# A change to a kernel

A Trainium2 kernel in raw Bass. Each change is traced through the code before it is run; then its result is given, and at the end why.

## The inputs

From the reference program:

~~~python
D_MODEL = 1024
BATCH = 1
SEQ = 256
DEPTH = 2
N_A = DEPTH // 2
N_B = DEPTH - N_A
HEAD_DIM = 64
CHUNK = 128
N_SG = 12
SG_WIDTH = N_SG * HEAD_DIM
DIL_PAIRS = ((128, 1), (512, 4), (2048, 16))
HEADS_PER_DIL = 4
N_DIL_HEADS = HEADS_PER_DIL * len(DIL_PAIRS)
DIL_Q_WIDTH = N_DIL_HEADS * HEAD_DIM
DIL_OUT_WIDTH = HEADS_PER_DIL * HEAD_DIM
N_MEM = 256
MEM_HEADS = 4
MEM_WIDTH = MEM_HEADS * HEAD_DIM
N_EXPERTS = 16
N_EXPERT_GROUPS = 4
EXPERTS_PER_GROUP = N_EXPERTS // N_EXPERT_GROUPS
TOP_K = 2
D_EXPERT = 1024
MOE_BLOCK = 128
ALPHA = (2 * DEPTH) ** 0.25
BETA = (8 * DEPTH) ** -0.25
LN_EPS = 1e-5
ATT_SCALE = 1.0 / math.sqrt(HEAD_DIM)
RET_HEADS = 8
RET_DK = 64
RET_DV = 128
RET_CHUNK = 128
RET_THETA = 10000.0
DSA_HEADS = 8
DSA_DIM = 64
ROT_DIM = DSA_DIM // 4
ROPE_THETA = 500000.0
IDX_HEADS = 4
IDX_DIM = 64
TOPK_MAX = 256
Q_BLOCK = 128
RWKV_HEADS = 8
RWKV_DIM = 64
DECAY_LORA = 64
AAA_LORA = 64
GATE_LORA = 128
RWKV_GN_EPS = 64e-5
D_FF = 2816
RMS_EPS = 1e-6
def setup_inputs(seed=0):
    out = dict(first_inputs(seed))
    for name, value in second_inputs(seed + 1).items():
        if name != "x":
            out[name + "_2"] = value
    return out
def setup_inputs(seed=0):
    import zlib
    import numpy as np
    out = dict(_drawn_inputs(seed))
    spreads = {}
    factors = {'sg_ln_g': 7.659,
     'sg_ln_b': 3.231,
     'norm_ffa_2': 2.7,
     'rwkv_w2_2': 8.0,
     'rwkv_a0_2': 2.848,
     'rwkv_k_k_2': 26.378,
     'rwkv_k_a_2': 5.21,
     'rwkv_ln_w_2': 16.819,
     'rwkv_ln_b_2': 23.986,
     'norm_ffb_2': 4.198,
     'norm_final_2': 22.842}
    for name, (base, spread) in spreads.items():
        noise = np.random.default_rng([zlib.crc32(name.encode()), seed]).standard_normal(out[name].shape)
        drawn = base * np.exp(spread * noise) if base else spread * noise
        out[name] = __import__('jax').numpy.asarray(drawn.astype(out[name].dtype))
    for name, factor in factors.items():
        out[name] = (out[name] * factor).astype(out[name].dtype)
    return out
~~~

## The kernel

This version passes the check below. Parts that the changes do not touch are left out, as marked.

~~~python
from contextlib import ExitStack
import math
import numpy as np
import concourse.bass as bass
from concourse import mybir
F32 = mybir.dt.float32
F32R = mybir.dt.float32r
I32 = mybir.dt.int32
ALU = mybir.AluOpType
ACT = mybir.ActivationFunctionType
AX = mybir.AxisListType
P = 128
D = 1024
KC = D // P
SEQ = 256
T = SEQ // P
LAYERS = 2
HD = 64
SG = 768
N_SG = SG // HD
# ... lines 21 to 23 left out
MEM_HEADS, MEM_W = 4, 256
EXPERTS, GROUPS = 16, 4
CAP = 64
PAIRS = EXPERTS // 2
D_FF = 2816
RH, RDV = 8, 128
# ... lines 30 to 40 left out
MARK = 3e38
# ... lines 42 to 47 stand in the diff
DQ, DKV, DKI = 3072, 3584, 3840
# ... lines 49 to 57 left out
PV_N = _n
# ... lines 59 to 76 stand in the diff
    f = np.float32
    i = np.arange(P)
    s, t = i[:, None], i[None, :]
    one = {}
# ... lines 81 to 92 left out
    two = {}
# ... lines 94 to 131 left out
        self.semaphore, self.step, self.n, self.base = semaphore, step, start, 0
# ... lines 133 to 135 left out
    def next(self, k=1):
        self.n += k
        return self.value(self.n)
    def peek(self):
        return self.value(self.n + 1)
class Ring:
    def __init__(self, size):
        self.size, self.n, self.rounds = size, 0, 0
    def take(self):
        place, turn = self.n % self.size, self.n // self.size
        self.n += 1
        return place, turn
    def value(self, turn, step=1):
        v = turn * step
        return v if isinstance(self.rounds, int) and self.rounds == 0 else self.rounds * step + v
def build(nc, a, out, regions=("A", "moe0", "B", "moe1", "two"), layers_two=LAYERS):
    (c1_at, _), (c2_at, _) = constants()
    NC = max(max(v[1] for v in c1_at.values()), max(v[1] for v in c2_at.values()))
    with ExitStack() as ctx:
        def sb(name, shape, dt=F32):
            return ctx.enter_context(nc.sbuf_tensor(name, shape, dt))
        def sem(name):
            return ctx.enter_context(nc.semaphore(name))
# ... lines 159 to 163 left out
        ring, ring_parts = sb_twice("weight_ring", [P, SLOTS, 2048])
        X = sb("x_tok", [P, T, D])
        XT, XH = sb_twice("x_chan", [P, KC, SEQ])
        H, H_parts = sb_twice("h_tok", [P, T, D])
# ... lines 168 to 171 left out
        ps = ctx.enter_context(nc.psum_tensor("psum", [P, 8, 512], F32))
        def view(at, *shape, of=W):
            size = int(np.prod(shape))
            assert at + size <= ARENA, (at, shape)
            v = of[:, at:at + size]
            if len(shape) == 2:
                v = v.rearrange("p (a b) -> p a b", b=shape[1])
            elif len(shape) == 3:
                v = v.rearrange("p (a b c) -> p a b c", b=shape[1], c=shape[2])
            elif len(shape) == 4:
                v = v.rearrange("p (a b c d) -> p a b c d", b=shape[1], c=shape[2], d=shape[3])
            return v
# ... lines 184 to 190 left out
        def tab(at, name, *shape):
            lo, hi = at[name]
            v = C[:, lo:hi]
            if shape:
# ... lines 195 to 209 stand in the diff
        s_aj = sem("sum_job_used")
        s_result = sem("result_in_x")
        s_nb = sem("passes_known")
# ... lines 213 to 218 stand in the diff
        block = ctx.enter_context(nc.Block())
        class Engine:
            def __init__(self, eng, name):
                self.e, self.name = eng, name
                self.jobs, self.pieces = Ring(SLOTS), Ring(BANKS)
                self.c = {k: Counter(s) for k, s in
                          (("acc", s_acc_full), ("accf", s_acc_free), ("v2p", s_v2p), ("a2p", s_a2p),
                           ("v2a", s_v2a), ("a2v", s_a2v), ("nb", s_nb), ("aj", s_aj),
                           ("hi", s_hi), ("split", s_split),
# ... lines 228 to 240 stand in the diff
            def measure(v):
                return v.n
            def enter(self, tag, *indices):
# ... lines 244 to 251 left out
                steps = TURN.setdefault(tag, {})
# ... lines 253 to 276 left out
            def fold(self, turns, per, old):
                if isinstance(turns, int) and isinstance(old, int):
# ... lines 279 to 285 stand in the diff
                return self.jobs.value((self.jobs.n - 1) // self.jobs.size + 1, 16)
            def high(self, in_h=False):
# ... lines 288 to 290 left out
                before = self.in_high.get(buf)
                self.in_high[buf] = self.jobs.n
                return buf, before
            def skip(self, k=1):
                self.pieces.n += k
# ... lines 296 to 301 left out
            def read_out(self, n):
                return self.pieces.value(n // BANKS + 2)
        class Tensor(Engine):
            def pad(self):
                while self.pieces.n % BANKS:
                    b = self.take()
                    self.e.wait_ge(s_free[b], self.emptied())
# ... lines 309 to 316 stand in the diff
                b = self.take()
                self.e.wait_ge(s_free[b], self.emptied())
                for lo, src, rows, cols in blocks:
                    last = nc.tensor.transpose(ps[0:cols, b, lo:lo + rows], src, ident[0:rows, 0:rows])
                last.then_inc(s_full[b], 1)
                return b
            def to_channels(self, src, n_chunks):
# ... lines 324 to 330 stand in the diff
                b = self.take()
                self.e.wait_ge(s_free[b], self.emptied())
                width = width or n
                w = ring[:, slot, :kc * width].rearrange("p (k n) -> p k n", n=width)
                for t in range(T):
# ... lines 336 to 341 stand in the diff
                slot = self.job()
                self.e.wait_ge(s_slot[slot], self.landed())
                b = self.take()
                self.e.wait_ge(s_free[b], self.emptied())
                w = ring[:, slot, :].rearrange("p (k n) -> p k n", n=BLK)
                for j in range(2):
                    for k in range(KC):
                        last = self.mm(ps[:, b, j * SEQ:(j + 1) * SEQ], w[:, k, j * P:(j + 1) * P],
                                       act[:, k, :], start=(k == 0), stop=(k == KC - 1))
# ... lines 351 to 373 stand in the diff
            def empty(self, jobs):
                for _ in range(jobs):
                    s, r = self.jobs.take()
                    self.e.wait_ge(s_used, self.in_use())
                    self.e.sem_inc(s_slot[s], 16)
            def pad(self):
                self.empty(-self.jobs.n % self.jobs.size)
        class Relay(Engine):
            def freed(self, jobs=1, pieces=1):
                for _ in range(pieces):
                    b, r = self.pieces.take()
                self.e.wait_ge(s_full[b], self.pieces.value(r + 1))
                self.jobs.n += jobs
                self.e.sem_inc(s_used, jobs)
            def pad(self):
                while self.pieces.n % BANKS:
                    self.pieces.n += 1
                k = -self.jobs.n % self.jobs.size
                if k:
                    b, r = (self.pieces.n - 1) % BANKS, (self.pieces.n - 1) // BANKS
                    self.e.wait_ge(s_full[b], self.pieces.value(r + 1))
                    self.jobs.n += k
                    self.e.sem_inc(s_used, k)
        class Lanes(Engine):
            def other_jobs(self, k):
                self.jobs.n += k
            def sync(self):
                self.e.drain()
            def pad(self, owner=False):
                while self.pieces.n % BANKS:
                    if owner:
                        b = self.take()
                        self.e.wait_ge(s_full[b], self.filled())
                        self.e.nop().then_inc(s_free[b], 1)
                    else:
                        self.skip()
                while self.jobs.n % self.jobs.size:
                    self.jobs.n += 1
        small = sb("small", [P, 1152])
        tiny_at = [0]
        def tiny(*shape):
            size = int(np.prod(shape))
            lo = tiny_at[0]
# ... lines 417 to 424 left out
# ... lines 425 to 431 stand in the diff
        special = lay.at
        UG, SGW, SWT = lay(T, 2 * SG), lay(N_SG, P), lay(N_SG, P)
        lay = Layout(special)
# ... lines 435 to 440 stand in the diff
# ... lines 441 to 448 left out
        CNT = tiny(8)
        POS2, GT2 = tiny(T, 2), tiny(T, 2)
# ... lines 451 to 457 stand in the diff
            return ps[:, b, :].rearrange("p (t n) -> p t n", n=BLK)
        def rows_of(h):
            return slice((h % 2) * HD, (h % 2) * HD + HD)
        pe, v, s, g, sp = (Tensor(nc.tensor, "pe"), Lanes(nc.vector, "v"), Lanes(nc.scalar, "s"),
                           Relay(nc.gpsimd, "g"), Stream(nc.sync, "sp"))
        def copy_channels(en, mine, dst, n_chunks, gain=None):
            for i, c in enumerate(range(0, n_chunks, 2)):
# ... lines 465 to 470 left out
                for j in range(m):
                    src, o = ps[:, b, j * SEQ:(j + 1) * SEQ], dst[:, c + j, :]
# ... lines 473 to 477 left out
                    elif mine:
                        last = nc.vector.tensor_copy(o, src)
# ... lines 480 to 492 stand in the diff
# ... lines 493 to 499 left out
                more = bias(h)
# ... lines 501 to 513 left out
        def s_scores(heads, probs, bias=False):
# ... lines 515 to 539 left out
        def pe_values(heads, probs, val, out_head, first, final, bank0=4):
# ... lines 541 to 596 left out
        def s_load_gb(gain, bias, n):
            s.e.wait_ge(s_v2a, s.c["v2a"].next())
            for j, x in enumerate((gain, bias) if bias is not None else (gain,)):
                s.e.dma_start(GB[:, j, 0:n], x.partition_broadcast(P)).then_inc(s_load["gb"], 16)
# ... lines 601 to 613 stand in the diff
            en.e.wait_ge(s_full[b], en.filled())
            if en is s:
                nc.scalar.activation(dst, heads2(b), ACT.Copy).then_inc(s_free[b], 1)
            else:
                nc.vector.tensor_copy(dst, heads2(b)).then_inc(s_free[b], 1)
# ... lines 619 to 627 left out
        def pe_a():
# ... lines 629 to 632 left out
# ... lines 633 to 639 stand in the diff
                pe.gemm_tok(XT)
# ... lines 641 to 643 left out
            for i in range(N_SG // 4):
# ... lines 645 to 669 stand in the diff
            s.e.dma_start(X[:, :, :], a["x"].rearrange("(t p) n -> p t n", p=P)).then_inc(s_load["x"], 16)
            s.e.dma_start(C[:, P:a["tables1"].shape[1]], a["tables1"][:, P:]).then_inc(s_load["tables1"], 16)
# ... lines 672 to 684 stand in the diff
                nc.scalar.activation(UG[:, :, i * BLK:(i + 1) * BLK], heads2(b), ACT.Gelu).then_inc(s_free[b], 1)
            copy_piece(s, QM)
# ... lines 687 to 700 stand in the diff
# ... lines 701 to 717 left out
            v_norm(UG[:, :, SG:2 * SG], SG, LN_EPS, GB[:, 0, 0:SG], GB[:, 1, 0:SG]).then_inc(s_v2p, 1)
# ... lines 719 to 724 stand in the diff
# ... lines 725 to 739 left out
            v_norm(X, D, LN_EPS, GB[:, 0, :], GB[:, 1, :]).then_inc(s_v2p, 1)
# ... lines 741 to 764 stand in the diff
            for _ in range(7):
                pe.gemm_chan(XT)
            for n in range(4):
                pe.e.wait_ge(s_free[(pe.pieces.n - 1 - n) % BANKS], pe.read_out(pe.pieces.n - 1 - n))
            for heads in DTHIRDS:
# ... lines 770 to 787 stand in the diff
            for i, heads in enumerate(DTHIRDS):
# ... lines 789 to 796 left out
            s_values(MH)
# ... lines 798 to 805 stand in the diff
# ... lines 806 to 850 left out
# ... lines 851 to 857 stand in the diff
            for heads in DTHIRDS:
# ... lines 859 to 869 stand in the diff
            for c in (0, 512):
                sp.load(a["w_out_b"][:, c:c + 512], 4, 512)
        def passes(en):
            en.e.wait_ge(s_nb, en.c["nb"].next())
            return en.e.value_load(NPASS[0:1, 0:1], min_val=1, max_val=SEQ // CAP)
        def loops(en, l, body, after_pass=None):
            nb = passes(en)
# ... lines 877 to 882 left out
# ... lines 883 to 888 stand in the diff
# ... lines 889 to 905 left out
            before = tab(c1_at, "before")
            pe.mm(ps[:, b, 0:16], before, E01[:, 0, :], start=True, stop=True)
            pe.mm(ps[:, b, 16:32], ones_t, E01[:, 0, :], start=True, stop=False)
            pe.mm(ps[:, b, 16:32], before, E01[:, 1, :], start=False, stop=True)
# ... lines 910 to 919 stand in the diff
                for i in range(2):
                    b = pe.take()
                    pe.e.wait_ge(s_free[b], pe.emptied())
# ... lines 923 to 929 stand in the diff
                pe.e.wait_ge(s_free[(pe.pieces.n - 1) % BANKS], pe.read_out(pe.pieces.n - 1))
                pe.pad()
# ... lines 932 to 978 stand in the diff
# ... lines 979 to 983 left out
            pe.mm(ps[:, 7, 0:P], zeros, zeros, start=False, stop=True, skip_group_check=True).then_inc(s_acc_full, 1)
        def s_moe(l):
# ... lines 986 to 991 stand in the diff
                last = nc.scalar.activation(PR[:, t, :], LG[:, t, :], ACT.Exp, bias=NMX[:, 0, t:t + 1],
                                            accum_out=LSUM[:, 0, t:t + 1])
            last.then_inc(s_a2v, 1)
# ... lines 995 to 1001 stand in the diff
                b = s.take()
                s.e.wait_ge(s_full[b], s.filled())
                nc.scalar.activation(XG[:, 0:4, :].rearrange("p a b -> p (a b)"), ps[:, b, :], ACT.Copy).then_inc(s_free[b], 1)
# ... lines 1005 to 1019 left out
                s.pad()
# ... lines 1021 to 1026 stand in the diff
            nc.vector.tensor_copy(LG[:, :, :], ps[:, b, 0:T * EXPERTS].rearrange("p (t n) -> p t n", t=T)).then_inc(s_free[b], 1)
# ... lines 1028 to 1090 left out
            for m in range(1, SEQ // CAP):
                nc.vector.tensor_scalar(CNT[:, m:m + 1], CNT[:, 0:1], float(m * CAP), None, ALU.is_gt)
# ... lines 1093 to 1102 stand in the diff
                for t in range(T):
# ... lines 1104 to 1141 left out
            last.then_inc(s_acc_free, 1)
            v.sync()
            v.e.wait_ge(s_load["gb"], 96 + 64 * l)
# ... lines 1145 to 1198 stand in the diff
        SS = tiny(T)
# ... lines 1200 to 1205 left out
        lay = Layout()
        AH, AL, XL = (lay(n, SEQ, of=W_parts) for n in (D_FF // P, D_FF // P, KC))
        FSIL, FTMP = lay(2, SEQ), lay(2, SEQ)
        HIGH = [ring_parts[:, RAW + i, :] for i in range(HIGHS)] + [H_parts.rearrange("p t n -> p (t n)")]
        lay = Layout()
# ... lines 1211 to 1214 left out
        RVT, RGT, QKT, STM, RO = lay(T, D), lay(T, D), lay(KC, SEQ), lay(4, 384), lay(T, D)
# ... lines 1216 to 1218 left out
        lay = Layout(branch)
        DCT = lay(KC, SEQ)
        IS, RL, WORKD, MASK = lay(T, SEQ), lay(T, SEQ), lay(T, SEQ), lay(T, SEQ)
        DPRB, DSB, DPTR = lay(DH, T, SEQ), lay(2, T, SEQ), lay(2, T, SEQ)
        TOP8 = tiny(T, 8)
        lay = Layout()
        WR_, WK_, LR, WA, KKN, LWT, PI, IPI = (lay(4, SEQ), lay(4, SEQ), lay(2, SEQ), lay(4, SEQ), lay(4, SEQ),
                                               lay(T, 512), lay(4, SEQ), lay(4, SEQ))
        MT = view(0, 2 * WH, 4 * CH)
        lay = Layout(8192)
# ... lines 1229 to 1236 left out
        YO, SST = lay(4, SEQ), lay(4, HD)
# ... lines 1238 to 1242 left out
        lo = 8192 + (1 + 1 + 1 + 2 + 2 + 3) * 1024
# ... lines 1244 to 1788 left out
        def pe_headsum(src, n_chunks=4):
# ... lines 1790 to 2265 left out
        def g_rwkv():
# ... lines 2267 to 2274 left out
            n_levels = int(math.log2(CH))
# ... lines 2276 to 2283 stand in the diff
                pe.e.wait_ge(s_v2p, pe.c["v2p"].next())
# ... lines 2285 to 2298 left out
                pe_ffn()
# ... lines 2300 to 2306 stand in the diff
                s.e.wait_ge(s_v2a, s.c["v2a"].next())
# ... lines 2308 to 2321 left out
                s_rms()
# ... lines 2323 to 2329 stand in the diff
                nc.vector.nop().then_inc(s_v2a, 1)
# ... lines 2331 to 2352 left out
            v.e.wait_ge(s_load["gb"], 176)
# ... lines 2354 to 2360 stand in the diff
                g_ffn()
# ... lines 2362 to 2367 left out
                for _ in range(4):
# ... lines 2369 to 2375 stand in the diff
                sp.blocks(w, RQ, DKI + BLK)
# ... lines 2377 to 2379 left out
# ... lines 2380 to 2390 stand in the diff
# ... lines 2391 to 2394 left out
            "two": {"pe": pe_two, "v": v_two, "s": s_two, "g": g_two, "sp": sp_two},
# ... lines 2396 to 2416 stand in the diff
            e.sem_inc(s_result, 1)
        @block.scalar
        def _(e):
# ... lines 2420 to 2427 stand in the diff
        def _(e):
# ... lines 2429 to 2444 left out
    (_, tables1), (_, tables2) = constants()
# ... lines 2446 to 2463 left out
~~~

## The check

Each version is built for the chip and then run in the instruction-level simulator with its race detector on. The run must end, and the outputs must be finite and agree with the reference within bounds. A version can fail by a data race, a semaphore race, a deadlock, NaN or inf, wrong values, a read of memory that it has not written, or a refusal by the build. The simulator fills memory that was never written with NaN and refuses most reads of bytes that still belong to an earlier tile. The race detector takes semaphore waits and drains, with what follows from them, as order. Queue order serves between TensorE's matmuls and transposes, except in the row-tile case below; on another engine it does not order a compute instruction's write after an earlier compute instruction's read, whatever the distance. It also counts as data races, when nothing orders them, two engines on one PSUM bank and 32-partition quadrant, reads included; two matmuls from different row tiles of one tiling mode into one bank and quadrant; and two Pool instructions in which different Q7 cores both read or both write the same 16 partitions, the cores being counted from each operand's start partition. A wait on an engine's compute instruction covers its earlier compute instructions. Most reads of SBUF or PSUM bytes last written under another tensor's name are refused, padding included.

## Change 1, to the kernel above

~~~diff
--- before.py
+++ after.py
@@ -42,6 +42,7 @@
 DECAY = math.exp(-0.5)
 SLOTS = 8
 RAW, HIGHS = 5, 3
+EXPERT_SLOTS = 6
 BANKS = 4
 BLK = 256
 RQ, RK, RV, RG = 0, 512, 1024, 2048
@@ -59,18 +60,18 @@
 PV_STEP = P // LAYERS
 TURN = {
     "moe0": {
-        ("pe", "jobs"): 24, ("pe", "pieces"): 12, ("pe", "v2p"): 1,
-        ("v", "jobs"): 24, ("v", "pieces"): 12,
-        ("s", "jobs"): 24, ("s", "pieces"): 12,
-        ("g", "jobs"): 24, ("g", "pieces"): 12, ("g", "half"): 9,
-        ("sp", "jobs"): 24,
+        ("pe", "jobs"): 12, ("pe", "pieces"): 12, ("pe", "v2p"): 1,
+        ("v", "jobs"): 12, ("v", "pieces"): 12,
+        ("s", "jobs"): 12, ("s", "pieces"): 12,
+        ("g", "jobs"): 12, ("g", "pieces"): 12, ("g", "half"): 3,
+        ("sp", "jobs"): 12,
     },
     "moe1": {
-        ("pe", "jobs"): 24, ("pe", "pieces"): 12, ("pe", "v2p"): 1,
-        ("v", "jobs"): 24, ("v", "pieces"): 12,
-        ("s", "jobs"): 24, ("s", "pieces"): 12,
-        ("g", "jobs"): 24, ("g", "pieces"): 12, ("g", "half"): 9,
-        ("sp", "jobs"): 24,
+        ("pe", "jobs"): 12, ("pe", "pieces"): 12, ("pe", "v2p"): 1,
+        ("v", "jobs"): 12, ("v", "pieces"): 12,
+        ("s", "jobs"): 12, ("s", "pieces"): 12,
+        ("g", "jobs"): 12, ("g", "pieces"): 12, ("g", "half"): 3,
+        ("sp", "jobs"): 12,
     },
 }
 def constants():
@@ -195,15 +196,16 @@
                 v = v.rearrange("p (a b) -> p a b", b=shape[-1])
             return v
         ident = tab(c1_at, "ident")
-        def stage_semaphores(tag):
+        def stage_semaphores(tag, slots):
             return ([sem(f"piece_full{b}{tag}") for b in range(BANKS)],
                     [sem(f"piece_free{b}{tag}") for b in range(BANKS)],
-                    [sem(f"slot_loaded{s}{tag}") for s in range(SLOTS)],
+                    [sem(f"slot_loaded{s}{tag}") for s in range(slots)],
                     sem("acc_full" + tag), sem("acc_free" + tag), sem("slots_used" + tag),
                     sem("vector_to_tensor" + tag), sem("scalar_to_tensor" + tag),
                     sem("vector_to_scalar" + tag), sem("scalar_to_vector" + tag))
-        FIRST, SECOND = stage_semaphores(""), stage_semaphores("_two")
-        s_full, s_free, s_slot, s_acc_full, s_acc_free, s_used, s_v2p, s_a2p, s_v2a, s_a2v = FIRST
+        RING_OF = {"A": SLOTS, "moe0": EXPERT_SLOTS, "B": SLOTS, "moe1": EXPERT_SLOTS, "two": RAW}
+        SEMS = {r: stage_semaphores("_" + r, slots) for r, slots in RING_OF.items()}
+        s_full, s_free, s_slot, s_acc_full, s_acc_free, s_used, s_v2p, s_a2p, s_v2a, s_a2v = SEMS["A"]
         def use(semaphores):
             nonlocal s_full, s_free, s_slot, s_acc_full, s_acc_free, s_used, s_v2p, s_a2p, s_v2a, s_a2v
             s_full, s_free, s_slot, s_acc_full, s_acc_free, s_used, s_v2p, s_a2p, s_v2a, s_a2v = semaphores
@@ -213,6 +215,7 @@
         s_hi, s_split = sem("high_parts"), sem("weights_split")
         s_gates = sem("gates_full")
         s_half = sem("expert_rows_used")
+        s_room = sem("arena_free_for_experts")
         s_load = {n: sem(f"loaded_{n}") for n in
                   ("x", "mem", "tables1", "tables2", "ident", "sgw", "router", "brouter", "gb", "rows", "lora", "w0")}
         s_out = sem("stored")
@@ -228,13 +231,12 @@
                            ("gates", s_gates), ("half", s_half))}
                 for k, s in s_load.items():
                     self.c["l_" + k] = Counter(s, 16)
-            def second(self):
-                use(SECOND)
-                self.jobs, self.pieces = Ring(RAW), Ring(BANKS)
+            def stage(self, name):
+                use(SEMS[name])
+                self.jobs, self.pieces = Ring(RING_OF[name]), Ring(BANKS)
                 self.next_high, self.in_high = 0, {}
-                for k, v in self.c.items():
-                    if not k.startswith("l_"):
-                        v.n, v.base = 0, 0
+                for k in ("acc", "accf", "v2p", "a2p", "v2a", "a2v"):
+                    self.c[k].n, self.c[k].base = 0, 0
             def all(self):
                 return [("jobs", self.jobs), ("pieces", self.pieces)] + list(self.c.items())
             @staticmethod
@@ -279,7 +281,7 @@
                     return turns * per + old
                 return self.e.snap(turns * per + old)
             def jobs_pad_check(self):
-                assert self.pieces.n % BANKS == 0 and self.jobs.n % SLOTS == 0, (self.name, self.pieces.n, self.jobs.n)
+                assert self.pieces.n % BANKS == 0 and self.jobs.n % self.jobs.size == 0, (self.name, self.pieces.n, self.jobs.n)
             def job(self):
                 return self.jobs.take()[0]
             def landed(self):
@@ -309,8 +311,6 @@
                     self.e.nop().then_inc(s_full[b], 1)
                 while self.jobs.n % self.jobs.size:
                     self.jobs.take()
-            def hold(self, b=0):
-                self.mm(ps[:, b, 0:1], ident, ident[:, 0:1], start=True, stop=True)
             def mm(self, *args, **kw):
                 return nc.tensor.matmul(*args, **kw)
             def transposes(self, blocks):
@@ -324,7 +324,7 @@
                 for c in range(0, n_chunks, 2):
                     self.transposes([(j * SEQ + t * P, src[:, t, (c + j) * P:(c + j + 1) * P], P, P)
                                      for j in range(min(2, n_chunks - c)) for t in range(T)])
-            def gemm_tok(self, act, kc=KC, n=BLK, col=0, width=None, slot=None):
+            def gemm_tok(self, act, kc=KC, n=BLK, col=0, width=None, slot=None, first_inc=None):
                 if slot is None:
                     slot = self.job()
                     self.e.wait_ge(s_slot[slot], self.landed())
@@ -336,6 +336,8 @@
                     for k in range(kc):
                         last = self.mm(ps[:, b, t * BLK:t * BLK + n], act[:, k, t * P:(t + 1) * P],
                                        w[:, k, col:col + n], start=(k == 0), stop=(k == kc - 1))
+                        if first_inc and t == 0 and k == 0:
+                            last.then_inc(first_inc, 1)
                 last.then_inc(s_full[b], 1)
                 return slot
             def gemm_chan(self, act):
@@ -351,23 +353,28 @@
                 last.then_inc(s_full[b], 1)
         class Stream(Engine):
             before = None
-            def second(self):
-                self.before = self.jobs
-                super().second()
-            def first_slots_free(self):
-                n = self.jobs.n
-                if self.before is not None and n <= RAW:
-                    self.e.wait_ge(FIRST[5], self.before.rounds * SLOTS + self.before.n + n)
+            def stage(self, name):
+                if name != "A":
+                    self.before = (s_used, self.jobs)
+                super().stage(name)
+            def wait_slot(self, held=()):
+                if self.jobs.n > self.jobs.size:
+                    self.e.wait_ge(s_used, self.in_use())
+                elif held:
+                    used, old = self.before
+                    last = max(old.n - 1 - (old.n - 1 - q) % old.size for q in held)
+                    n = old.size + last + 1
+                    r = old.rounds
+                    self.e.wait_ge(used, n if isinstance(r, int) and r == 0 else r * old.size + n)
             def load(self, src, n, width):
                 s, r = self.jobs.take()
-                self.first_slots_free()
-                self.e.wait_ge(s_used, self.in_use())
+                self.wait_slot(() if self.before is None else (2 + s // 2,))
                 self.e.dma_start(ring[:, s, :n * width].rearrange("p (k n) -> p k n", n=width),
                                  src.rearrange("(k p) n -> p k n", p=P)).then_inc(s_slot[s], 16)
             def in_use(self):
                 n = self.jobs.n
                 r = self.jobs.rounds
-                return n if isinstance(r, int) and r == 0 else r * SLOTS + n
+                return n if isinstance(r, int) and r == 0 else r * self.jobs.size + n
             def blocks(self, w, lo, hi):
                 for c in range(lo, hi, BLK):
                     self.load(w[:, c:min(c + BLK, hi)], KC, min(BLK, hi - c))
@@ -425,7 +432,7 @@
         lay = Layout()
         MEMT = lay(KC, SEQ)
         after_mem = lay.at
-        QM, MK, MV = lay(2, SEQ), lay(2, SEQ), lay(T, MEM_W)
+        QM, MK0, MV0 = lay(2, SEQ), lay(2, SEQ), lay(T, MEM_W)
         PRB = lay(DIL_HEADS, T, SEQ)
         PTR = lay(2, T, SEQ)
         CAT = lay(KC, SEQ)
@@ -435,6 +442,8 @@
         QT, KT, VV = lay(6, SEQ), lay(6, SEQ), lay(T, SG)
         SBUFF, BIAS = lay(2, T, SEQ), lay(2, T, SEQ)
         lay = Layout(after_mem)
+        EXPERT_ROWS = [view(13568, 4, D), view(17664, 4, D)] + \
+            [ring[:, 2 * i:2 * i + 2, :].rearrange("p s (k n) -> p (s k) n", n=D) for i in range(4)]
         XG, PM, PG, PGT = lay(KC, P), lay(T, P), lay(T, P), lay(SEQ)
         SILU, HG, HT, YD = lay(2, 2 * BLK), lay(D), lay(KC, P), lay(D)
         LSUM, MX, NMX, RCP = (tiny(DIL_HEADS, T) for _ in range(4))
@@ -451,7 +460,7 @@
         IOTAB = tiny(CAP)
         LSE, LW = tiny(DIL_HEADS, T), tiny(DIL_HEADS, T)
         LM, LS4 = tiny(DIL_OUT, T), tiny(DIL_OUT, T)
-        NPASS = sb("n_passes", [1, 1], I32)
+        NPASS = sb("n_passes", [1, 2], I32)
         ones_t = tab(c1_at, "ones")
         BUF = {"scores": SBUFF, "ptr": PTR}
         def heads2(b):
@@ -480,13 +489,15 @@
                     else:
                         last = nc.scalar.activation(o, src, ACT.Copy)
                 last.then_inc(s_free[b], 1)
-        def pe_scores(heads, q, k):
+        def pe_scores(heads, q, k, first_inc=None):
             for h in heads:
                 b = pe.take()
                 pe.e.wait_ge(s_free[b], pe.emptied())
                 for t in range(T):
                     last = pe.mm(ps[:, b, t * SEQ:(t + 1) * SEQ], q(h)[:, t * P:(t + 1) * P], k(h),
                                  start=True, stop=True)
+                    if first_inc and h == heads[0] and t == 0:
+                        last.then_inc(first_inc, 1)
                 last.then_inc(s_full[b], 1)
         def v_scores(heads, probs, bias=None):
             for h in heads:
@@ -601,13 +612,13 @@
         def v_gb_free():
             v.sync()
             nc.vector.nop().then_inc(s_v2a, 1)
-        def memory_kv(l):
-            return {"pe": lambda: (pe.gemm_chan(MEMT), pe.gemm_tok(MEMT)),
-                    "g": lambda: (g.freed(), g.freed()),
-                    "sp": lambda: (sp.blocks(a["w_mem_k"][l], 0, MEM_W), sp.blocks(a["w_mem_v"][l], 0, MEM_W))}
+        MK = [MK0, H[:, 0, 0:2 * SEQ].rearrange("p (a b) -> p a b", b=SEQ)]
+        MV = [MV0, H[:, 1, 0:T * MEM_W].rearrange("p (a b) -> p a b", b=MEM_W)]
         mem_q = lambda h: QM[rows_of(h), h // 2, :]
-        mem_k = lambda h: MK[rows_of(h), h // 2, :]
-        mem_v = lambda h, jt: MV[:, jt, h * HD:(h + 1) * HD]
+        def mem_k(l):
+            return lambda h: MK[l][rows_of(h), h // 2, :]
+        def mem_v(l):
+            return lambda h, jt: MV[l][:, jt, h * HD:(h + 1) * HD]
         MH = list(range(MEM_HEADS))
         def copy_piece(en, dst):
             b = en.take()
@@ -633,7 +644,8 @@
             pe.to_channels(X, KC)
             pe.e.wait_ge(s_free[(2) % BANKS], pe.read_out(2))
             pe.e.wait_ge(s_free[(3) % BANKS], pe.read_out(3))
-            memory_kv(0)["pe"]()
+            pe.gemm_chan(MEMT)
+            pe.gemm_tok(MEMT)
             pe.e.wait_ge(s_free[(6) % BANKS], pe.read_out(6))
             pe.e.wait_ge(s_free[(7) % BANKS], pe.read_out(7))
             for _ in range(2 * SG // BLK):
@@ -645,25 +657,26 @@
                 pe.transposes([(j * P, SGW[:, i * 4 + j, :], P, P) for j in range(4)])
             pe.transposes([(0, SGBR[:, :], N_SG, P)])
             pe.e.wait_ge(s_free[(q_piece) % BANKS], pe.read_out(q_piece))
-            pe_scores(MH, mem_q, mem_k)
+            pe_scores(MH, mem_q, mem_k(0))
+            pe.gemm_chan(MEMT)
             pe.e.wait_ge(s_v2p, pe.c["v2p"].next())
             for i in range(3):
                 b = pe.take()
                 pe.e.wait_ge(s_free[b], pe.emptied())
                 for j in range(4):
                     h = i * 4 + j
-                    for c in range(T):
-                        last = pe.mm(ps[:, b, j * P + c * HD:j * P + (c + 1) * HD], SWT[:, h, :],
-                                     UG[:, c, SG + h * HD:SG + (h + 1) * HD], start=True, stop=True)
+                    last = pe.mm(ps[:, b, j * P:(j + 1) * P], SWT[:, h, :],
+                                 UG[:, :, SG + h * HD:SG + (h + 1) * HD], start=True, stop=True)
                 last.then_inc(s_full[b], 1)
-            pe_values(MH, PRB, mem_v, lambda h: h, True, True)
+            pe_values(MH, PRB, mem_v(0), lambda h: h, True, True)
             pe.e.wait_ge(s_v2p, pe.c["v2p"].next())
             pe.to_channels(UG, 6)
             for n in range(3):
                 pe.e.wait_ge(s_free[(pe.pieces.n - 1 - n) % BANKS], pe.read_out(pe.pieces.n - 1 - n))
             pe.e.wait_ge(s_acc_free, pe.c["accf"].peek())
-            for _ in range(4):
-                pe.gemm_tok(CAT)
+            for n in range(4):
+                pe.gemm_tok(CAT, first_inc=None if n else s_room)
+            pe.gemm_tok(MEMT)
         def s_a():
             s.e.dma_start(C[:, 0:P], a["tables1"][:, 0:P]).then_inc(s_load["ident"], 16)
             s.e.dma_start(H[:, :, :], a["mem"].rearrange("(t p) n -> p t n", p=P)).then_inc(s_load["mem"], 16)
@@ -672,13 +685,12 @@
             s.e.dma_start(SGW[:, :, :], a["sg_w"].rearrange("g p q -> p g q")).then_inc(s_load["sgw"], 16)
             s.e.dma_start(SGBR[:, :], a["sg_b"]).then_inc(s_load["sgw"], 16)
             s_load_gb(a["sg_ln_g"], a["sg_ln_b"], SG)
-            s.other_jobs(2 + 7 + 4)
             s.e.dma_start(WR[:, :, :], a["w_router"].rearrange("(k p) n -> p k n", p=P)).then_inc(s_load["router"], 16)
             s.e.dma_start(BR[:, :], a["b_router"].partition_broadcast(P)).then_inc(s_load["brouter"], 16)
             copy_channels(s, 0, MEMT, KC)
             copy_channels(s, 0, XT, KC)
-            copy_piece(s, MK)
-            copy_piece(s, MV)
+            copy_piece(s, MK[0])
+            copy_piece(s, MV[0])
             for i in range(2 * SG // BLK):
                 b = s.take()
                 s.e.wait_ge(s_full[b], s.filled())
@@ -687,14 +699,15 @@
             s.skip(4)
             s_scores(MH, PRB)
             s_root()
+            copy_piece(s, MK[1])
             s.skip(3)
             s_values(MH)
             s_load_gb(a["ln1_g"][0], a["ln1_b"][0], D)
             copy_channels(s, 0, CAT, 6)
             s.skip(4)
             s_root()
+            copy_piece(s, MV[1])
         def v_a():
-            v.other_jobs(2 + 7 + 4)
             v_gb_free()
             copy_channels(v, 1, MEMT, KC)
             copy_channels(v, 1, XT, KC)
@@ -719,6 +732,7 @@
             v_gb_free()
             v_normalise_now = lambda: v_normalise(MH, PRB, RCP)
             v_normalise_now()
+            v.skip()
             for i in range(3):
                 b = v.take()
                 v.e.wait_ge(s_full[b], v.filled())
@@ -741,24 +755,27 @@
             v_gb_free()
         def g_a():
             g.skip(8)
-            memory_kv(0)["g"]()
-            for _ in range(7):
+            for _ in range(2 + 7):
                 g.freed()
-            g.skip(4 + 4 + 3 + 4 + 3)
-            g.c["acc"].n += 1
-            for _ in range(4):
+            g.skip(4 + 4)
+            g.freed()
+            g.skip(3 + 4 + 3)
+            for _ in range(4 + 1):
                 g.freed()
         def sp_a():
             sp.e.wait_ge(s_load["mem"], 16)
-            memory_kv(0)["sp"]()
+            sp.blocks(a["w_mem_k"][0], 0, MEM_W)
+            sp.blocks(a["w_mem_v"][0], 0, MEM_W)
             sp.blocks(a["w_in_a"], 0, 2 * SG + MEM_W)
+            sp.blocks(a["w_mem_k"][1], 0, MEM_W)
             sp.blocks(a["w_out_a"], 0, D)
+            sp.blocks(a["w_mem_v"][1], 0, MEM_W)
         DHEADS = [d * DIL_OUT + o for o in range(DIL_OUT) for d in range(3)]
         DTHIRDS = [DHEADS[i:i + 4] for i in range(0, DIL_HEADS, 4)]
         slopes = [float(2.0 ** (-8.0 * (h + 1) / DIL_HEADS)) for h in range(DIL_HEADS)]
         def pe_b():
-            memory_kv(1)["pe"]()
             pe.e.wait_ge(s_v2p, pe.c["v2p"].next())
+            pe.stage("B")
             pe.to_channels(X, KC)
             for n in range(4):
                 pe.e.wait_ge(s_free[(pe.pieces.n - 1 - n) % BANKS], pe.read_out(pe.pieces.n - 1 - n))
@@ -770,18 +787,16 @@
                 pe_scores(heads, lambda h: QT[rows_of(h), h // 2, :], lambda h: KT[rows_of(h), h // 2, :])
                 pe.gemm_tok(XT)
             pe_values(DHEADS, PRB, lambda h, jt: VV[:, jt, h * HD:(h + 1) * HD], lambda h: h % DIL_OUT, True, True)
-            pe_scores(MH, mem_q, mem_k)
-            pe_values(MH, PRB, mem_v, lambda h: h, True, True)
+            pe_scores(MH, mem_q, mem_k(1), first_inc=s_room)
+            pe_values(MH, PRB, mem_v(1), lambda h: h, True, True)
             pe.e.wait_ge(s_acc_free, pe.c["accf"].peek())
             for i in range(2):
                 slot = None
                 for j in range(2):
                     slot = pe.gemm_tok(CAT, kc=4, col=j * BLK, width=2 * BLK, slot=slot)
         def s_b():
-            s.other_jobs(2 + 10 + 2)
             s_load_gb(a["ln1_g"][1], a["ln1_b"][1], D)
-            copy_piece(s, MK)
-            copy_piece(s, MV)
+            s.stage("B")
             copy_channels(s, 0, XT, KC)
             for dst in [QT[:, 0:2], QT[:, 2:4], QT[:, 4:6], QM, KT[:, 0:2], KT[:, 2:4], KT[:, 4:6]]:
                 copy_piece(s, dst)
@@ -798,8 +813,7 @@
             s.skip(4)
             s_root()
         def v_b():
-            v.other_jobs(2 + 10 + 2)
-            v.skip(2)
+            v.stage("B")
             copy_channels(v, 1, XT, KC)
             v.skip(7)
             dist = tab(c1_at, "reldist", SEQ)
@@ -851,7 +865,7 @@
             v_norm(X, D, LN_EPS, GB[:, 0, :], GB[:, 1, :]).then_inc(s_v2p, 1)
             v_gb_free()
         def g_b():
-            memory_kv(1)["g"]()
+            g.stage("B")
             g.skip(4)
             for _ in range(7):
                 g.freed()
@@ -859,11 +873,10 @@
                 g.skip(len(heads))
                 g.freed()
             g.skip(DIL_HEADS + 2 * MEM_HEADS)
-            g.c["acc"].n += 2
             for _ in range(2):
                 g.freed(1, 2)
         def sp_b():
-            memory_kv(1)["sp"]()
+            sp.stage("B")
             sp.blocks(a["w_in_b"], 0, DIL_HEADS * HD + MEM_W)
             sp.blocks(a["w_k_shared"], 0, SG)
             sp.blocks(a["w_v_shared"], 0, SG)
@@ -883,6 +896,7 @@
             en.leave(nb * PAIRS)
         def pe_moe(l):
             pe.e.wait_ge(s_v2p, pe.c["v2p"].next())
+            pe.stage(f"moe{l}")
             pe.to_channels(X, KC)
             for n in range(4):
                 pe.e.wait_ge(s_free[(pe.pieces.n - 1 - n) % BANKS], pe.read_out(pe.pieces.n - 1 - n))
@@ -910,10 +924,8 @@
             pe.mm(ps[:, b, 32:48], ones_t, E01[:, 0, :], start=True, stop=False)
             pe.mm(ps[:, b, 32:48], ones_t, E01[:, 1, :], start=False, stop=True).then_inc(s_full[b], 1)
             pe.pad()
-            def pair_rows(x, k):
-                return x.rearrange("p (j q k) -> p j k q", q=P, k=2)[:, k // 2, k % 2, :]
-            def row_pair(sl):
-                return ring[:, sl, :].rearrange("p (k n) -> p k n", n=D)
+            def every_fourth(x, k):
+                return x.rearrange("p (j q k) -> p j k q", q=P, k=4)[:, k // 4, k % 4, :]
             def body(pr):
                 pe.e.wait_ge(s_v2p, pe.c["v2p"].next())
                 pe.transposes([(t * P, PG[:, t, :], P, P) for t in range(T)])
@@ -923,7 +935,7 @@
                     for kk in range(4):
                         k = i * 4 + kk
                         for t in range(T):
-                            last = pe.mm(ps[:, b, kk * P:(kk + 1) * P], pair_rows(X[:, t, :], k), PM[:, t, :],
+                            last = pe.mm(ps[:, b, kk * P:(kk + 1) * P], every_fourth(X[:, t, :], k), PM[:, t, :],
                                          start=(t == 0), stop=(t == T - 1))
                     last.then_inc(s_full[b], 1)
                 pe.e.wait_ge(s_free[(pe.pieces.n - 2) % BANKS], pe.read_out(pe.pieces.n - 2))
@@ -932,47 +944,47 @@
                 opened = [pe.take() for _ in range(4)]
                 for b in opened:
                     pe.e.wait_ge(s_free[b], pe.emptied())
-                for j in range(4):
+                for j in range(2):
                     for m in range(2):
                         slots = []
                         for e in range(2):
                             slots.append(pe.job())
                             pe.e.wait_ge(s_slot[slots[-1]], pe.landed())
-                        for kk in range(2):
+                        for kk in range(4):
                             for half in range(2):
                                 for e in range(2):
                                     last = pe.mm(ps[e * CAP:(e + 1) * CAP, opened[2 * m + half], :],
-                                                 XG[:, 2 * j + kk, e * CAP:(e + 1) * CAP],
-                                                 row_pair(slots[e])[:, kk, half * 512:(half + 1) * 512],
-                                                 start=(j == 0 and kk == 0), stop=(j == 3 and kk == 1))
-                                if j == 3 and kk == 1:
+                                                 XG[:, 4 * j + kk, e * CAP:(e + 1) * CAP],
+                                                 EXPERT_ROWS[slots[e]][:, kk, half * 512:(half + 1) * 512],
+                                                 start=(j == 0 and kk == 0), stop=(j == 1 and kk == 3))
+                                if j == 1 and kk == 3:
                                     last.then_inc(s_full[opened[2 * m + half]], 1)
-                        if j < 3:
+                        if j == 0:
                             last.then_inc(s_half, 1)
                 up_piece = pe.pieces.n - 2
                 for i in range(2):
                     pe.e.wait_ge(s_free[(up_piece + i) % BANKS], pe.read_out(up_piece + i))
-                    pe.transposes([(jj * P, pair_rows(HG, i * 4 + jj), P, P) for jj in range(4)])
+                    pe.transposes([(jj * P, every_fourth(HG, i * 4 + jj), P, P) for jj in range(4)])
                 pe.e.wait_ge(s_free[(pe.pieces.n - 2) % BANKS], pe.read_out(pe.pieces.n - 2))
                 pe.e.wait_ge(s_free[(pe.pieces.n - 1) % BANKS], pe.read_out(pe.pieces.n - 1))
                 opened = [pe.take() for _ in range(2)]
                 for b in opened:
                     pe.e.wait_ge(s_free[b], pe.emptied())
-                for j in range(4):
+                for j in range(2):
                     slots = []
                     for e in range(2):
                         slots.append(pe.job())
                         pe.e.wait_ge(s_slot[slots[-1]], pe.landed())
-                    for kk in range(2):
+                    for kk in range(4):
                         for half in range(2):
                             for e in range(2):
                                 last = pe.mm(ps[e * CAP:(e + 1) * CAP, opened[half], :],
-                                             HT[:, 2 * j + kk, e * CAP:(e + 1) * CAP],
-                                             row_pair(slots[e])[:, kk, half * 512:(half + 1) * 512],
-                                             start=(j == 0 and kk == 0), stop=(j == 3 and kk == 1))
-                            if j == 3 and kk == 1:
+                                             HT[:, 4 * j + kk, e * CAP:(e + 1) * CAP],
+                                             EXPERT_ROWS[slots[e]][:, kk, half * 512:(half + 1) * 512],
+                                             start=(j == 0 and kk == 0), stop=(j == 1 and kk == 3))
+                            if j == 1 and kk == 3:
                                 last.then_inc(s_full[opened[half]], 1)
-                    if j < 3:
+                    if j == 0:
                         last.then_inc(s_half, 1)
                 for half in range(2):
                     pe.e.wait_ge(s_free[(pe.pieces.n - 2 + half) % BANKS], pe.read_out(pe.pieces.n - 2 + half))
@@ -986,6 +998,7 @@
             if l == 0:
                 s_load_rows()
             s_load_gb(a["ln2_g"][l], a["ln2_b"][l], D)
+            s.stage(f"moe{l}")
             copy_channels(s, 0, XT, KC)
             s.e.wait_ge(s_v2a, s.c["v2a"].next())
             for t in range(T):
@@ -995,7 +1008,7 @@
             s.skip(2)
             s.pad()
             def body(pr):
-                s.other_jobs(3 * KC)
+                s.other_jobs(12)
                 b = s.take()
                 s.e.wait_ge(s_full[b], s.filled())
                 nc.scalar.activation(PGT[:, :], ps[:, b, 0:SEQ], ACT.Copy).then_inc(s_free[b], 1)
@@ -1021,6 +1034,7 @@
             loops(s, l, body)
             s_root()
         def v_moe(l):
+            v.stage(f"moe{l}")
             copy_channels(v, 1, XT, KC)
             b = v.take()
             v.e.wait_ge(s_full[b], v.filled())
@@ -1093,10 +1107,11 @@
             v.sync()
             nc.vector.tensor_reduce(CNT[:, 4:5], CNT[:, 1:SEQ // CAP], AX.X, ALU.add)
             v.sync()
+            nc.vector.tensor_copy(NPASS[0:1, 1:2], CNT[0:1, 4:5])
             nc.vector.tensor_scalar(NPASS[0:1, 0:1], CNT[0:1, 4:5], 1.0, None, ALU.add).then_inc(s_nb, 1)
             v.pad(owner=True)
             def body(pr):
-                v.other_jobs(3 * KC)
+                v.other_jobs(12)
                 nc.vector.tensor_copy(POS2[:, :, :], PSEL[:, :, bass.ds(pr * 2, 2)])
                 nc.vector.tensor_copy(GT2[:, :, :], GATES[:, :, bass.ds(pr * 2, 2)])
                 v.sync()
@@ -1145,54 +1160,55 @@
             v_norm(X, D, LN_EPS, GB[:, 0, :], GB[:, 1, :]).then_inc(s_v2p, 1)
             v_gb_free()
         def g_moe(l):
+            g.stage(f"moe{l}")
             g.skip(6)
             g.pad()
             def body(pr):
                 g.skip(3)
                 g.pad()
-                for _ in range(6):
+                for _ in range(2):
                     g.e.wait_ge(s_half, g.c["half"].next())
                     g.jobs.n += 2
                     g.e.sem_inc(s_used, 2)
                 g.freed(2, 2)
                 g.freed(2, 2)
                 g.skip(2)
-                for _ in range(3):
+                for _ in range(1):
                     g.e.wait_ge(s_half, g.c["half"].next())
                     g.jobs.n += 2
                     g.e.sem_inc(s_used, 2)
                 g.freed(2, 2)
                 g.pad()
             loops(g, l, body)
-            g.c["acc"].n += 1
         def sp_moe(l):
-            sp.pad()
+            sp.stage(f"moe{l}")
             def one(w, e, j, pr):
                 sl, r = sp.jobs.take()
-                src = a[w][l, bass.ds(pr * 2 + e, 1), j * 2 * P:(j + 1) * 2 * P, :]
+                src = a[w][l, bass.ds(pr * 2 + e, 1), j * 4 * P:(j + 1) * 4 * P, :]
                 sp.e.lower_val(src.offset * 4)
-                sp.e.wait_ge(s_used, sp.in_use())
-                sp.e.dma_start(ring[:, sl, :].rearrange("p (k n) -> p k n", n=D),
-                               src.rearrange("o (p k) n -> p (o k) n", p=P)).then_inc(s_slot[sl], 16)
-            def gate_and_up(pr, lo, hi):
-                for j in range(lo, hi):
-                    for w in ("w_gate", "w_up"):
-                        for e in range(2):
-                            one(w, e, j, pr)
-            def rest_of(pr):
-                gate_and_up(pr, 2, 4)
-                for j in range(4):
+                if sp.jobs.n <= 2:
+                    sp.e.wait_ge(s_room, l + 1)
+                else:
+                    sp.wait_slot((2 * (sl - 2), 2 * (sl - 2) + 1))
+                sp.e.dma_start(EXPERT_ROWS[sl], src.rearrange("o (p k) n -> p (o k) n", p=P)).then_inc(s_slot[sl], 16)
+            def first_six(pr):
+                for j, w in ((0, "w_gate"), (0, "w_up"), (1, "w_gate")):
                     for e in range(2):
-                        one("w_down", e, j, pr)
-            gate_and_up(0, 0, 2)
-            nb = passes(sp)
-            steps = sp.e.snap(nb * PAIRS - 1)
+                        one(w, e, j, pr)
+            def other_six(pr):
+                for j, w in ((1, "w_up"), (0, "w_down"), (1, "w_down")):
+                    for e in range(2):
+                        one(w, e, j, pr)
+            first_six(0)
+            sp.e.wait_ge(s_nb, sp.c["nb"].next())
+            more = sp.e.value_load(NPASS[0:1, 1:2], min_val=0, max_val=SEQ // CAP - 1)
+            steps = sp.e.snap(more * PAIRS + (PAIRS - 1))
             with sp.e.Fori(0, steps) as i:
                 sp.enter(f"moe{l}", (i, 1))
-                rest_of(sp.e.snap(i & (PAIRS - 1)))
-                gate_and_up(sp.e.snap((i + 1) & (PAIRS - 1)), 0, 2)
+                other_six(sp.e.snap(i & (PAIRS - 1)))
+                first_six(sp.e.snap((i + 1) & (PAIRS - 1)))
             sp.leave(steps)
-            rest_of(PAIRS - 1)
+            other_six(PAIRS - 1)
         PV = tiny(PV_N)
         PV_BOTH = tiny(LAYERS * PV_STEP)
         OMMU, OMKA = tiny(RW_CHUNKS), tiny(4)
@@ -2276,8 +2292,7 @@
             g.skip(6 + WH + 2 + 6 * (n_levels - 2) + 4 + 4 + 6 * N_CH - 4 + 5)
         def pe_two():
             pe.e.wait_ge(s_v2p, pe.c["v2p"].next())
-            pe.hold()
-            pe.second()
+            pe.stage("two")
             pe_params()
             for l in range(layers_two):
                 pe_ffn()
@@ -2300,7 +2315,7 @@
         def s_two():
             s_load_gb(a["norm_final_2"], None, D)
             s.e.dma_start(C[:, P:a["tables2"].shape[1]], a["tables2"][:, P:]).then_inc(s_load["tables2"], 16)
-            s.second()
+            s.stage("two")
             s.skip()
             s.pad()
             for l in range(layers_two):
@@ -2323,7 +2338,7 @@
                 s_ffn(pv("norm_ffb"))
             s_rms()
         def v_two():
-            v.second()
+            v.stage("two")
             v_params()
             for l in range(layers_two):
                 v.sync()
@@ -2354,7 +2369,7 @@
             for t in range(T):
                 nc.vector.tensor_tensor(X[:, t, :], H[:, t, :], GB[:, 0, :], ALU.mult)
         def g_two():
-            g.second()
+            g.stage("two")
             g.skip()
             g.pad()
             for l in range(layers_two):
@@ -2369,7 +2384,7 @@
                     g.freed()
                 g_ffn()
         def sp_two():
-            sp.second()
+            sp.stage("two")
             for l in range(layers_two):
                 w = of_layer("w_in_2", l)
                 sp_ffn("ffa_w_in_2", "ffa_w_out_2", l)
@@ -2380,11 +2395,6 @@
                 sp_merge_rwkv(w, l)
                 sp.blocks(of_layer("w_out_2", l), 0, D)
                 sp_ffn("ffb_w_in_2", "ffb_w_out_2", l)
-        def end_of_stream(en):
-            if en is v:
-                v.pad(owner=True)
-            else:
-                en.pad()
         STAGES = {
             "A": {"pe": pe_a, "v": v_a, "s": s_a, "g": g_a, "sp": sp_a},
             "moe0": {"pe": lambda: pe_moe(0), "v": lambda: v_moe(0), "s": lambda: s_moe(0),
@@ -2396,21 +2406,19 @@
         }
         def program(en, name):
             BUF.update(scores=SBUFF, ptr=PTR)
-            use(FIRST)
+            use(SEMS["A"])
             for r in regions:
                 STAGES[r][name]()
-                end_of_stream(en)
         @block.tensor
         def _(e):
             program(pe, "pe")
         @block.vector
         def _(e):
-            for stage in (FIRST, SECOND):
-                use(stage)
+            for stage in RING_OF:
+                use(SEMS[stage])
                 for b in range(BANKS):
                     e.sem_inc(s_free[b], 1)
                 e.sem_inc(s_acc_free, 1)
-            use(FIRST)
             nc.vector.memset(ROWS[:, :], 0.0)
             program(v, "v")
             v.sync()
@@ -2420,8 +2428,8 @@
             program(s, "s")
         @block.gpsimd
         def _(e):
-            for stage, slots in ((SECOND, RAW), (FIRST, SLOTS)):
-                use(stage)
+            for stage, slots in RING_OF.items():
+                use(SEMS[stage])
                 e.sem_inc(s_used, slots)
             program(g, "g")
         @block.sync
~~~

### Trace

1. The hunks in order.
 - Constants: `EXPERT_SLOTS = 6`; `TURN` has 12 jobs per pair, `half` 3.
 - `stage_semaphores` gives one set per stage (A, moe0, B, moe1, two); `s_room` is added; `second` becomes `stage(name)`, which resets rings and six counters.
 - `hold` and `end_of_stream` are removed; `gemm_tok` and `pe_scores` get `first_inc`; `Stream.wait_slot` is added.
 - `MK`, `MV` become pairs, layer 1 living in `H`; `EXPERT_ROWS` has two arena slots and four ring pairs; `NPASS` is two wide.
 - Stage A computes layer 1's memory keys and values; the spatial matmul merges its `c` loop; MoE loads are 512 rows, `every_fourth` replaces `pair_rows`.
 - `sp_moe` has `first_six`, `other_six`; the initial semaphore increments cover all stages.

2. Semaphore count. Each set holds 4 + 4 + slots + 7. Five sets give 75 + (8+6+8+6+5) = 108. The Trainium skill gives 256 per core, and the other names are a few dozen at most. Closed.

3. Job counts. In A `sp_a` streams 1+1+7+1+4+1 = 15 jobs. `g_a` frees 9, 1, 5 = 15. Pieces on PE: 4+4 (mem, X), 2, 7, 3+1 transposes, 4 scores, 1 (keys 1), 3, 4 values, 3, 4, 1 = 41. `g_a`: 8+9+8+1+10+5 = 41. On `s`, keys 1 are copied after the scores, and values 1 last after `s.skip(4)`; `v.skip()` covers keys 1. Counts agree.

4. `wait_slot` after A: `old.n` = 15, size 8. For held (0, 1): 14-(14-0)%8 = 8 and 14-(14-1)%8 = 9, so n = 8+9+1 = 18, meaning 10 frees on top of the initial 8. Job 9 is the last user of slot 1. For held (6, 7): 14 and 7, n = 23, all 15 freed. The formula holds.

5. MoE jobs: per pair gate 4, up 4, down 4 = 12, two rounds of 6. PE order is (j0 gate e0,e1), (j0 up), (j1 gate), (j1 up), (down j0), (down j1), the order of `first_six` and `other_six`. `g` frees 2+2+2+2 then 2+2 = 12; `half` rises 2 then 1 = 3. The PE condition `if j == 0` lies outside the `kk` loops and inside `m`, so two increments. Steps are more*8+7, one fewer than nb*8, and the tail runs the last pair. Closed.

6. Row order: `"o (p k) n -> p (o k) n"` with 512 rows gives row j*512+p*4+k. `every_fourth` gives column j*512+q*4+k%4. Chunk 4j+kk matches on both the gate/up and the down side.

7. Arena slots: `MEMT` 0–2048, `QM`, `MK0`, `MV0` to 3584, `PRB` to 9728, `PTR` to 10752, `CAT` to 12800. `UG`, `SGW`, `SWT` reach 18944; B's `QT`...`BIAS` reach 19456. Expert slots are 13568–21760. Can the load overwrite live data? In A `s_room` rises with the first `CAT` gemm, after `to_channels(UG, 6)` on the same PE queue; matmuls complete in program order by the Trainium skill's TensorE page. In B it rises on the first memory score, after the `VV` values. In A `SWT` overlays `SBUFF` while memory scores run, so those scores cannot be using `SBUFF`. The ends look ordered; the total ARENA is not printed.

8. Layer 1's keys and values sit in `H` under the name `H`, written by ScalarE. Does PE see them in B? Keys 1 are piece 25, bank 1; piece 29 waits on that bank's `s_free`. Values 1 precede the moe0 copies of `s` whose increments PE waits for. The MoE lines printed do not touch `H`.

9. Stage boundary A to moe0. The removed `end_of_stream` ran `pe.pad()`, whose lines are
 `b = self.take()` / `self.e.wait_ge(s_free[b], self.emptied())`, and later pieces kept on the same `s_free` semaphores. Now `pe_moe` does
 `pe.e.wait_ge(s_v2p, ...)`, `pe.stage("moe0")`, `pe.to_channels(X, KC)`. The new set's `s_free[b]` was raised to 1 by the vector engine at the start, so each of the first four pieces waits for 1, which has nothing to do with A's last pieces. The only order with A's readers is the `s_v2p` wait.

10. Which readers does that wait cover? A's pieces 36–39 (the `CAT` gemms, banks 0, 1, 2, 3) are consumed by VectorE before `v_norm(X, ...).then_inc(s_v2p, 1)`, so they are covered. Piece 40 is `pe.gemm_tok(MEMT)`, bank 40 % 4 = 0, read by `copy_piece(s, MV[1])` on ScalarE.

11. Is that copy ordered before the `v2p` increment? The end of `s_a` is `s.skip(4)`, `s_root()`, `copy_piece(s, MV[1])`. In this `v_norm` VectorE waits for ScalarE only for the square root, whose increment belongs to `s_root`, issued before the copy. A wait on an engine's compute instruction covers its earlier compute instructions, not later ones. After it `v` normalises X and raises `s_v2p` with nothing of ScalarE left to wait for. The copy's own `s_free[0]` increment goes to A's set, which PE no longer waits on. GpSimd's last `freed()` waits only on `s_full`, so it shows the matmul done, not the copy.

12. Does another wait close it? Before `to_channels` PE has only the `v2p` wait and the already satisfied moe0 `s_free[0]` >= 1. The moe0 piece 0 is in bank 0: its transposes write all 128 partitions of bank 0 while ScalarE may still be reading piece 40 there. X's transposes need only X. The four `read_out` waits come after all four pieces have been issued. No line closes it. The Trainium skill's PSUM page makes two engines in one bank and quadrant a collision, and a reader against a TensorE write is exactly such a pair.

13. Other boundaries: B's last pieces are read by `v` before its norm, so `v2p` covers them. The MoE's last pieces lead through `YD` to the accumulators, read by `v`. Those are ordered; only A has a ScalarE piece after the last root.

14. The merged spatial matmul has moving `UG[:, :, 64 columns]`, [128, 2, 64], and output of 128 columns, element order c then column, as before. The contraction stays 128. This is legal as an access pattern; whether the builder compares ranks is not printed.

15. Weighing: counts, slot waits and row orders come out right. The unordered pair is ScalarE's copy of piece 40 from bank 0 against the first transposes of moe0 into bank 0. It exists on every schedule for a detector that goes by semaphore order, even if the copy usually ends in time. A data race, a PSUM bank conflict, is forecast, with a build refusal the lesser possibility.

Verdict before the run: it fails with a data race (chance of passing: 13 in 100).

### Result

The version failed with a data race.

~~~text
PsumBankConflict: PSUM bank conflict (core 0): PE WRITE(psum) and the earlier Activation READ(psum) both use PSUM bank 0, partitions 0-31, and nothing orders them: the earlier instruction is Activation instruction #49 and engine PE is only synchronized with Activation instructions through #48.
Prior Instruction I-17235 : ACT Activation wait:S[piece_full0_A]>=11 out=[dt.float32@h_tok_set+1024:[[2048, 128], [1, 512]]] in=[dt.float32@psum_set:[[4096, 128], [1, 512]], 0, 1, 0] func=ActivationFunctionType.Copy  update:S[piece_free0_A]++1
Current Instruction I-479 :  PE Matmult wait:S[piece_free0_moe0]>=1 out=[dt.float32@psum_set:[[4096, 128], [1, 128]]] in=[dt.float32@tables_set:[[4320, 128], [1, 128]], dt.float32@x_tok_set:[[2048, 128], [1, 128]]] start_tensor_calc=True stop_tensor_calc=True is_transpose=True tile_size=(128, 128) tile_position=(0, 0) 
~~~

## Trying a fix

Steps 9 to 12 found it: the Activation read of `h_tok` from bank 0, which waits for `piece_full0_A` at 11, is `copy_piece(s, MV[1])` on piece 40. PE's transpose waits only for `piece_free0_moe0` at 1, and PE knows Activation through #48, not #49. PE must await that copy on stage A's own semaphore.

~~~diff
--- before.py
+++ after.py
@@ -678,4 +678,5 @@
                 pe.gemm_tok(CAT, first_inc=None if n else s_room)
             pe.gemm_tok(MEMT)
+            pe.e.wait_ge(s_free[(pe.pieces.n - 1) % BANKS], pe.read_out(pe.pieces.n - 1))
         def s_a():
             s.e.dma_start(C[:, 0:P], a["tables1"][:, 0:P]).then_inc(s_load["ident"], 16)
~~~

With 41 pieces taken, the wait names bank 0 and 40 // 4 + 2 = 12: the initial increment plus eleven reads, the last being the copy. It stands before `pe.stage`, so it uses stage A's semaphore. ScalarE's copy needs only the finished matmul and the square root, which depends on nothing PE issues later, so no deadlock arises. The remaining risk is a later fault hidden so far, in the slot waits inside the loops or the arena's reuse. Chance of passing: 82 in 100.

The patched version passed the check.

The run confirms that this wait orders ScalarE's last read of bank 0 before moe0's transposes and brings no deadlock; the patched version was not run on a chip. The forecast's "Activation read of `h_tok`" is misworded: the copy reads PSUM bank 0 and writes `h_tok`. The patch cures the fault. PE issues the transposes into bank 0 first, so any wait for the copy placed before them also holds back those into banks 1 to 3. Placing `copy_piece(s, MV[1])` before `s_root()` is another place, untested. What the forecast says of the square root rests on left-out lines.

## Why change 1 failed

The deciding rule, that two engines may not use one PSUM bank and quadrant unordered, is in the check and the Trainium skill's PSUM page, which reports a hardware error and wrong data for colliding reads. Before the change one set of `s_free` served A and moe0, and A had only padding, no matmul, after the `CAT` gemms. Results on a chip can be wrong when the copy runs late; the version was not run there.

The trace in hindsight. Step 12 decided it, resting on the boundary found in step 9 and piece 40 found in step 10. The recounts hold: 108 stage semaphores, 15 jobs, 41 pieces, thresholds 18 and 23, and arena ends 18944 and 19456.

Step 11 inferred the body of `s_root` from left-out lines, which the message's 48 against 49 bears out. Steps 10 and 13 took VectorE's reads of the last pieces from left-out lines, and step 7 inferred from the overlay that A's scores leave `SBUFF` alone. In the simulator the patched version's pass raised no fault over those, the arena size, the values kept in `H` or the merged operand of step 14.

To carry over. When a change gives each stage its own bank semaphores, starting free, check that every last reader of a PSUM bank in the old stage, on each engine, is ordered before the new stage's first write there. Look hardest at a piece added after the engine's last handshake.
